# A change to a kernel

A Trainium2 kernel in raw Bass. Each change is traced through the code before it is run; then its result is given, and at the end why.

## The inputs

From the reference program:

~~~python
D_MODEL = 2048
BATCH = 1
SEQ = 256
DEPTH = 1
HEAD_DIM = 128
A_Q_HEADS = 8
A_KV_HEADS = 2
A_WINDOW = 128
A_BLOCK = 128
B_HEADS = 8
GRID_W = 64
B_WIN_R = 8
B_WIN_C = 16
B_QBLK_R = 8
B_QBLK_C = 16
D_FF = 5632
MACARON_W = 0.5
RMS_EPS = 1e-6
NEG_INF = -1e30
A_Q_W = A_Q_HEADS * HEAD_DIM
A_KV_W = A_KV_HEADS * HEAD_DIM
B_W = B_HEADS * HEAD_DIM
IN_PROJ_W = A_Q_W + 2 * A_KV_W + 3 * B_W + 2 * D_MODEL
kernel_name = "hybrid_window_gqa_natten2d_macaron"
_drawn_inputs = setup_inputs
def setup_inputs(seed: int = 0) -> dict:
    key = jax.random.key(seed)
    ks = jax.random.split(key, 20)
    f32 = jnp.float32
    def w(k, shape, fan_in):
        return jax.random.normal(k, shape, f32) * (fan_in ** -0.5)
    def gain(k):
        return 1.0 + 0.05 * jax.random.normal(k, (DEPTH, D_MODEL), f32)
    return {
        "x": jax.random.normal(ks[0], (BATCH, SEQ, D_MODEL), f32),
        "ffn1_pre_g": gain(ks[1]),
        "ffn1_w_in": w(ks[2], (DEPTH, D_MODEL, 2 * D_FF), D_MODEL),
        "ffn1_w_out": w(ks[3], (DEPTH, D_FF, D_MODEL), D_FF),
        "ffn1_post_g": gain(ks[4]),
        "mix_pre_g": gain(ks[5]),
        "w_in": w(ks[6], (DEPTH, D_MODEL, IN_PROJ_W), D_MODEL),
        "b_gate": 0.01 * jax.random.normal(ks[7], (DEPTH, 2 * D_MODEL), f32),
        "sink_a": jax.random.normal(ks[8], (DEPTH, A_Q_HEADS), f32),
        "rpb_b": 0.02 * jax.random.normal(ks[9], (DEPTH, B_HEADS, 2 * B_WIN_R - 1, 2 * B_WIN_C - 1), f32),
        "w_up_a": w(ks[10], (DEPTH, A_Q_W, D_MODEL), A_Q_W),
        "w_up_b": w(ks[11], (DEPTH, B_W, D_MODEL), B_W),
        "w_out": w(ks[12], (DEPTH, D_MODEL, D_MODEL), D_MODEL),
        "mix_post_g": gain(ks[13]),
        "ffn2_pre_g": gain(ks[14]),
        "ffn2_w_in": w(ks[15], (DEPTH, D_MODEL, 2 * D_FF), D_MODEL),
        "ffn2_w_out": w(ks[16], (DEPTH, D_FF, D_MODEL), D_FF),
        "ffn2_post_g": gain(ks[17]),
    }
def setup_inputs(seed=0):
    import zlib
    import numpy as np
    out = dict(_drawn_inputs(seed))
    spreads = {}
    factors = {'b_gate': 8.0, 'rpb_b': 6.602, 'ffn2_post_g': 3.582}
    for name, (base, spread) in spreads.items():
        noise = np.random.default_rng([zlib.crc32(name.encode()), seed]).standard_normal(out[name].shape)
        drawn = base * np.exp(spread * noise) if base else spread * noise
        out[name] = __import__('jax').numpy.asarray(drawn.astype(out[name].dtype))
    for name, factor in factors.items():
        out[name] = (out[name] * factor).astype(out[name].dtype)
    return out
~~~

## The kernel

This version passes the check below. Parts that the changes do not touch are left out, as marked.

~~~python
import concourse.bass as bass
from concourse import mybir
import numpy as np
F32 = mybir.dt.float32
F32R = mybir.dt.float32r
ALU = mybir.AluOpType
ACT = mybir.ActivationFunctionType
AX = mybir.AxisListType
P = 128
SEQ = 256
TT = SEQ // P
D = 2048
DC = D // P
DFF = 5632
FC = DFF // P
NB = 512
QK_BLOCKS = 9
GATE_BLOCKS = 2 * D // NB
A_Q, A_KV, B_H = 8, 2, 8
HD = 128
SCALE = HD ** -0.5
GRID_W, ROWS = 64, SEQ // 64
RPB_C = 31
RPB_USED = 2 * ROWS - 1
PADW = 2 * GRID_W - 1
EPS = 1e-6
RAW = 4
WS = 8
SKEW = 8
UNITS = 24
RPB_FIRST = 32
RPB_EVERY = 36
WARM = 16
FFN_IN_BLOCKS = 2 * DFF // NB
OUT_BLOCKS = D // NB
C_F1IN = 0
C_F1OUT = C_F1IN + FFN_IN_BLOCKS * DC
C_QKV = C_F1OUT + OUT_BLOCKS * FC
C_GATE = C_QKV + QK_BLOCKS * DC
C_UP = C_GATE + GATE_BLOCKS * DC
C_WOUT = C_UP + OUT_BLOCKS * 2 * A_Q
C_F2IN = C_WOUT + OUT_BLOCKS * DC
C_F2OUT = C_F2IN + FFN_IN_BLOCKS * DC
C_END = C_F2OUT + OUT_BLOCKS * FC
B_F1IN = 0
B_F1OUT = B_F1IN + FFN_IN_BLOCKS
B_QKV = B_F1OUT + OUT_BLOCKS
B_GATE = B_QKV + QK_BLOCKS
B_UP = B_GATE + GATE_BLOCKS
B_WOUT = B_UP + 2 * OUT_BLOCKS
B_F2IN = B_WOUT + OUT_BLOCKS
B_F2OUT = B_F2IN + FFN_IN_BLOCKS
B_END = B_F2OUT + OUT_BLOCKS
M_F1 = 0
M_MIX = FFN_IN_BLOCKS // 2
M_F2 = M_MIX + OUT_BLOCKS
QK_HEADS = [(0, 4), (4, 4), (8, 2), (10, 4), (14, 4), (18, 4), (22, 4)]
SLOPES = [2.0 ** (-8.0 * (i + 1) / A_Q) for i in range(A_Q)]
def freed_before(b):
    return b // 2 * TT
def chunks_through(b):
    for first_b, first_c, chunks in ((B_F2OUT, C_F2OUT, FC), (B_F2IN, C_F2IN, DC), (B_WOUT, C_WOUT, DC), (B_UP, C_UP, 8),
                                     (B_QKV, C_QKV, DC), (B_F1OUT, C_F1OUT, FC), (B_F1IN, C_F1IN, DC)):
        if b >= first_b:
            return first_c + (b - first_b + 1) * chunks
def in_second_ring(c):
    return any(n - WS <= c < n or n + WS <= c < n + 2 * WS for n in (C_QKV, C_F2IN))
def slots_of(c):
    return 2 * WS if any(n - WS <= c < n + 2 * WS for n in (C_QKV, C_F2IN)) else WS
def roots_through(norm, t=0):
    return norm + norm // 2 + 1 + (t if norm % 2 else 0)
def unit_tile(u):
    if u < 2 * SKEW:
        return u % SKEW, range(u // SKEW, u // SKEW + 1)
    return u - SKEW, range(TT)
def layer_kernel(nc, x, ffn1_pre_g, ffn1_w_in, ffn1_w_out, ffn1_post_g, mix_pre_g, w_in, b_gate,
# ... lines 77 to 80 left out
    with ctx:
        at = [((nc.sbuf_base + 31) // 32) * 32]
        def place(name, shape, dt, offset=None):
            size = int(np.prod(shape[1:])) * 4
            if offset is None:
                size = -(-size // 32) * 32
                offset = at[0]
                at[0] += size
            return nc.alloc_sbuf_tensor_at(name, shape, dt, offset=offset), offset
        h, _ = place("h", [P, TT, D], F32)
        XH, _ = place("XH", [P, DC, SEQ], F32R)
        XL, o_xl = place("XL", [P, DC, SEQ], F32R)
        MH, o_m = place("MH", [P, FC, SEQ], F32R)
        ML, _ = place("ML", [P, FC, SEQ], F32R)
        raw, _ = place("raw", [P, RAW, 2, NB], F32)
        WH, _ = place("WH", [P, WS, NB], F32R)
        WL, _ = place("WL", [P, WS, NB], F32R)
        tmp, o_tmp = place("tmp", [P, TT, NB], F32)
        YL, o_yl = place("YL", [P, 8, 2, SEQ], F32R)
        ident, _ = place("ident", [P, P], F32)
        gainT, _ = place("gainT", [P, 3 * DC], F32)
        sink, _ = place("sink", [P, A_Q], F32)
        ssq, _ = place("ssq", [P, 6, TT, OUT_BLOCKS], F32)
        ms, _ = place("ms", [P, 6, TT], F32)
        rstd, _ = place("rstd", [P, 6, TT], F32)
        neghalf, _ = place("neghalf", [P, TT], F32)
        smax, _ = place("smax", [P, 16, TT], F32)
        nmax, _ = place("nmax", [P, 16, TT], F32)
        psum_, _ = place("psum_", [P, 16, TT], F32)
        esink, _ = place("esink", [P, 16, TT], F32)
        rinv, _ = place("rinv", [P, 16, TT], F32)
        fg, _ = place("fg", [P, TT, D], F32, o_yl)
        gp_ffn, _ = place("gp_ffn", [P, D], F32, o_xl)
        o = o_m
        QT, _ = place("QT", [P, 26, SEQ], F32, o); o += 26 * SEQ * 4
        V, _ = place("V", [P, TT, 10 * HD], F32, o); o += TT * 10 * HD * 4
        o_gates = o
        gates, _ = place("gates", [P, TT, 2 * D], F32, o); o += TT * 2 * D * 4
        biasB, _ = place("biasB", [P, B_H, TT, SEQ], F32, o)
        YH, _ = place("YH", [P, 8, 2, SEQ], F32R, o); o += 8 * 2 * SEQ * 4
        distA, _ = place("distA", [P, TT, SEQ], F32, o); o += TT * SEQ * 4
        o_mask = o
        maskB, _ = place("maskB", [P, TT, SEQ], F32, o); o += TT * SEQ * 4
        assert o == o_m + 2 * FC * SEQ * 4
        gp_mix, _ = place("gp_mix", [P, D], F32, o_gates)
        EH, _ = place("EH", [P, WS, NB], F32R, o_m)
        EL, _ = place("EL", [P, WS, NB], F32R, o_m + FC * SEQ * 4)
        prob = [place("prob_b", [P, TT, SEQ], F32, o_tmp)[0],
                place("prob_a", [P, TT, SEQ], F32, o_mask)[0]]
        probT, _ = place("probT", [P, TT, SEQ], F32, o_tmp + TT * SEQ * 4)
        rpad, _ = place("rpad", [B_H * RPB_USED, PADW], F32, o_yl)
        xT, _ = place("xT", [P, DC, SEQ], F32, o_yl)
        gainsT, _ = place("gainsT", [P, 3 * DC], F32, o_tmp)
        rscr = nc.dram_tensor("rpb_padded", [B_H * RPB_USED * GRID_W * PADW], F32)
        acc = ctx.enter_context(nc.psum_tensor("acc", [P, 4, NB], F32))
        tp = ctx.enter_context(nc.psum_tensor("tp", [P, 4, NB], F32))
        def weight_hi(c):
            return (EH if in_second_ring(c) else WH)[:, c % WS, :]
        def weight_lo(c):
            return (EL if in_second_ring(c) else WL)[:, c % WS, :]
        def turned(u):
            return tp[:, u % 4, 0:len(unit_tile(u)[1]) * P]
        def unit_of(x, u):
            c, tiles = unit_tile(u)
            return x[:, c, tiles[0] * P:(tiles[-1] + 1) * P]
        def sem(name):
            return ctx.enter_context(nc.semaphore(name))
        xT_landed = [sem(f"xT_landed{i}") for i in range(OUT_BLOCKS)]
        x_landed = [sem(f"x_landed{i}") for i in range(OUT_BLOCKS)]
        raw_landed = [sem(f"raw_landed{i}") for i in range(RAW)]
        gain_landed, sink_landed, post_gain_landed, gate_bias_landed, masks_landed = map(
            sem, ["gain_landed", "sink_landed", "post_gain_landed", "gate_bias_landed", "masks_landed"])
        rpb_landed = [sem(f"rpb_landed{i}") for i in range(B_H)]
        ident_ready, consts_ready, gain_ready, bias_ready = map(
            sem, ["ident_ready", "consts_ready", "gain_ready", "bias_ready"])
        pad_zeroed, pad_landed, pad_stored = map(sem, ["pad_zeroed", "pad_landed", "pad_stored"])
        hi_ready, lo_ready, chunk_done = sem("hi_ready"), sem("lo_ready"), sem("chunk_done")
        half_done = sem("half_done")
        acc_freed = [sem("acc_freed0"), sem("acc_freed1")]
        h_ready, xt_turned, xt_hi, xt_lo = map(sem, ["h_ready", "xt_turned", "xt_hi", "xt_lo"])
        squares_ready, ms_ready, rstd_ready = map(sem, ["squares_ready", "ms_ready", "rstd_ready"])
        m_ready, mt_turned, mt_hi, mt_lo = map(sem, ["m_ready", "mt_turned", "mt_hi", "mt_lo"])
        qt_turned, qt_act, qt_dve = map(sem, ["qt_turned", "qt_act", "qt_dve"])
        scores_done, logits_ready, nmax_ready, exp_ready, prob_ready = map(
            sem, ["scores_done", "logits_ready", "nmax_ready", "exp_ready", "prob_ready"])
        prob_turned, probT_ready, y_done, y_hi, y_lo = map(
            sem, ["prob_turned", "probT_ready", "y_done", "y_hi", "y_lo"])
        sig_ready = sem("sig_ready")
        dve_step = sem("dve_step")
        stored = sem("stored")
        W1I, W1O, WIN, WOUT = ffn1_w_in[0], ffn1_w_out[0], w_in[0], w_out[0]
        W2I, W2O, UPA, UPB = ffn2_w_in[0], ffn2_w_out[0], w_up_a[0], w_up_b[0]
        x_tiles = x.rearrange("b (t p) d -> p (b t) d", p=P)
        out_tiles = out.rearrange("b (t p) d -> p (b t) d", p=P)
        block = ctx.enter_context(nc.Block())
        @block.sync
        def _(sp):
            def load(chunk, weights, chunks, col, more=0):
                for k in range(0, chunks, 2):
                    piece = (chunk + k) // 2
                    if piece >= RAW:
                        sp.wait_ge(lo_ready, 2 * (piece - RAW) + 2 + more)
                    src = weights[k * P:(k + 2) * P, bass.ds(col, NB)].rearrange("(c p) n -> p c n", p=P)
                    sp.dma_start(raw[:, piece % RAW, :, :], src).then_inc(raw_landed[piece % RAW], 16)
            def ffn(c_in, c_out, wi, wo, begun=0):
                if begun:
                    load(c_in + begun, wi[(begun - DC) * P:, :], 2 * DC - begun, DFF)
                    load(c_in + 2 * DC, wi, DC, NB)
                else:
                    load(c_in, wi, DC, 0)
                with sp.Fori(1 if begun else 0, DFF // NB - 1) as i:
                    load(c_in + DC, wi, DC, i * NB + DFF, i * (2 * DC))
                    load(c_in + 2 * DC, wi, DC, i * NB + NB, i * (2 * DC))
                load(c_out - DC, wi, DC, 2 * DFF - NB)
                for b in range(OUT_BLOCKS):
                    load(c_out + b * FC, wo, FC, b * NB)
            sp.dma_start(gainsT[:, :], pre_gains).then_inc(gain_landed, 16)
            for j in range(OUT_BLOCKS):
                sp.dma_start(xT[:, 4 * j:4 * j + 4, :], x_turned[:, 4 * j:4 * j + 4, :]).then_inc(xT_landed[j], 16)
                load(C_F1IN + 2 * j, W1I[2 * j * P:, :], 2, 0)
            load(C_F1IN + 8, W1I[8 * P:, :], 4, 0)
            for j in range(2):
                sp.dma_start(h[:, :, j * NB:(j + 1) * NB], x_tiles[:, :, j * NB:(j + 1) * NB]).then_inc(x_landed[j], 16)
                load(C_F1IN + 12 + 2 * j, W1I[(12 + 2 * j) * P:, :], 2, 0)
            for j in range(2, 4):
                sp.dma_start(h[:, :, j * NB:(j + 1) * NB], x_tiles[:, :, j * NB:(j + 1) * NB]).then_inc(x_landed[j], 16)
                load(C_F1IN + DC + 2 * j - 4, W1I[(2 * j - 4) * P:, :], 2, DFF)
            ffn(C_F1IN, C_F1OUT, W1I, W1O, DC + 4)
            for b in range(QK_BLOCKS + GATE_BLOCKS):
                load(C_QKV + b * DC, WIN, DC, b * NB)
            for u in range(OUT_BLOCKS):
                load(C_UP + u * 16, UPA, 8, u * NB)
                load(C_UP + u * 16 + 8, UPB, 8, u * NB)
            for b in range(OUT_BLOCKS):
                load(C_WOUT + b * DC, WOUT, DC, b * NB)
            ffn(C_F2IN, C_F2OUT, W2I, W2O)
            for t in range(TT):
                for j in range(OUT_BLOCKS):
                    sp.wait_ge(h_ready, (2 * TT + t) * OUT_BLOCKS + j + 1)
                    sp.dma_start(out_tiles[:, t, j * NB:(j + 1) * NB], h[:, t, j * NB:(j + 1) * NB]).then_inc(stored, 16)
            sp.wait_ge(stored, 16 * TT * OUT_BLOCKS)
        @block.gpsimd
        def _(pool):
            pool.memset(ident[:, :], 0.0).then_inc(ident_ready, 1)
            pool.wait_ge(ident_ready, 1)
            pool.affine_select(out=ident[:, :], in_=ident[:, :], compare_op=ALU.not_equal, fill=1.0, base=0,
                               pattern=[[-1, P]], channel_multiplier=1).then_inc(ident_ready, 1)
            pool.dma_start(sink[:, :], sink_a.broadcast_to([P, A_Q])).then_inc(sink_landed, 16)
            def inverse_root(n):
                pool.wait_ge(consts_ready, 1)
                pool.wait_ge(ms_ready, roots_through(n))
                pool.tensor_tensor(rstd[:, n, :], ms[:, n, :], neghalf[:, :], ALU.pow).then_inc(rstd_ready, 1)
            def inverse_root_of(n, t):
                pool.wait_ge(ms_ready, roots_through(n, t))
                pool.tensor_tensor(rstd[:, n, t:t + 1], ms[:, n, t:t + 1], neghalf[:, t:t + 1], ALU.pow).then_inc(rstd_ready, 1)
            inverse_root(0)
            pool.wait_ge(xt_lo, DC)
            pool.memset(rpad[:, :], 0.0).then_inc(pad_zeroed, 1)
            pool.wait_ge(pad_zeroed, 1)
            for hd in range(B_H):
                pool.dma_start(rpad[hd * RPB_USED:(hd + 1) * RPB_USED, GRID_W - 16:GRID_W - 16 + RPB_C],
                               rpb_b[0, hd, 8 - ROWS:7 + ROWS, :]).then_inc(pad_landed, 16)
            pool.wait_ge(pad_landed, 16 * B_H)
            for hd in range(B_H):
                pool.wait_ge(chunk_done, RPB_FIRST + hd * RPB_EVERY)
                rows = slice(hd * RPB_USED, (hd + 1) * RPB_USED)
                pool.dma_start(rscr[:].rearrange("(a c b) -> a c b", c=GRID_W, b=PADW)[rows],
                               rpad[rows, :].unsqueeze(1).broadcast_to([RPB_USED, GRID_W, PADW])).then_inc(pad_stored, 16)
            pool.wait_ge(pad_stored, 16 * B_H)
            pool.wait_ge(chunk_done, C_F1OUT)
            pool.dma_start(gp_ffn[:, :], ffn1_post_g.broadcast_to([P, D])).then_inc(post_gain_landed, 16)
            for t in range(TT):
                inverse_root_of(1, t)
            pool.wait_ge(chunk_done, C_QKV)
            pool.dma_start(distA[:, :, :], alibi_dist.rearrange("(t p) k -> p t k", p=P)).then_inc(masks_landed, 16)
            pool.dma_start(maskB[:, :, :], natten_mask.rearrange("(t p) k -> p t k", p=P)).then_inc(masks_landed, 16)
            inverse_root(2)
            for hd in range(B_H):
                for r in range(ROWS):
                    pool.wait_ge(chunk_done, C_QKV + hd * DC + 12 + 4 * r)
                    half = slice((r % 2) * GRID_W, (r % 2 + 1) * GRID_W)
                    first = (hd * RPB_USED + ROWS - 1 - r) * GRID_W * PADW + GRID_W - 1
                    src = bass.AP(rscr, first, [[PADW - 1, GRID_W], [GRID_W * PADW, ROWS], [1, GRID_W]])
                    dst = biasB[half, hd, r // 2, :].rearrange("p (a b) -> p a b", a=ROWS)
                    pool.dma_start(dst, src).then_inc(rpb_landed[hd], 16)
            for b in range(GATE_BLOCKS):
                pool.wait_ge(chunk_done, C_GATE + b * DC + 2)
                if b:
                    pool.wait_ge(gate_bias_landed, 16 * TT * b)
                cols = slice(b * NB, (b + 1) * NB)
                for t in range(TT):
                    pool.dma_start(gates[:, t, cols], b_gate[:, cols].broadcast_to([P, NB])).then_inc(gate_bias_landed, 16)
            pool.wait_ge(m_ready, TT * OUT_BLOCKS)
            pool.dma_start(gp_mix[:, :], mix_post_g.broadcast_to([P, D])).then_inc(post_gain_landed, 16)
            for t in range(TT):
                inverse_root_of(3, t)
            inverse_root(4)
            pool.wait_ge(chunk_done, C_F2OUT)
            pool.dma_start(gp_ffn[:, :], ffn2_post_g.broadcast_to([P, D])).then_inc(post_gain_landed, 16)
            for t in range(TT):
                inverse_root_of(5, t)
        @block.scalar
        def _(act):
            def split_hi(c, more=0):
                if c % 2 == 0:
                    act.wait_ge(raw_landed[c // 2 % RAW], 16 * (c // 2 // RAW + 1) + more * (16 // (2 * RAW)))
                if c >= WS:
                    act.wait_ge(chunk_done, c - slots_of(c) + 1 + more)
                act.activation(weight_hi(c), raw[:, c // 2 % RAW, c % 2, :], ACT.Copy).then_inc(hi_ready, 1)
            def first_hi(c):
                act.wait_ge(xT_landed[c // 4], 16)
                act.activation(XH[:, c, :], xT[:, c, :], ACT.Copy, scale=gainT[:, c:c + 1]).then_inc(xt_hi, 1)
            def normed_hi(n, u):
                c = unit_tile(u)[0]
# ... lines 295 to 297 left out
            def squares_before(norm, j, t):
                count = TT * OUT_BLOCKS * norm + TT * j + t
                if count >= TT:
                    act.wait_ge(squares_ready, count - TT + 1)
# ... lines 302 to 309 left out
            def silu_gate(b, j, norm, di=0):
# ... lines 311 to 313 left out
                for t in range(TT):
                    act.activation(tmp[:, t, :], acc[:, 2 * (b % 2) + t, :], ACT.Silu,
                                   scale=rstd[:, norm, t:t + 1]).then_inc(acc_freed[b % 2], 1)
            def turned_hi(j, dst, first, di=0):
                act.wait_ge(mt_turned, j + 2 + di)
                for t in range(TT):
                    act.activation(dst[:, bass.ds(first, 4), t * P:(t + 1) * P],
                                   tp[:, t, :].rearrange("p (a b) -> p a b", a=4), ACT.Copy).then_inc(mt_hi, 1)
            def out_squares(b, norm, j):
                act.wait_ge(chunk_done, chunks_through(b))
                for t in range(TT):
                    squares_before(norm, j, t)
                    act.activation(tmp[:, t, :], acc[:, 2 * (b % 2) + t, :], ACT.Square,
                                   accum_out=ssq[:, norm, t, j:j + 1]).then_inc(squares_ready, 1)
# ... lines 328 to 361 left out
            def ffn(c_in, c_out, b_in, b_out, m0, norm, n):
                if n == 0:
                    for c in range(DC):
                        first_hi(c)
                        split_hi(c_in + c)
                        if c >= 14:
                            h_square(0, 0, c - 14)
                    for c in range(DC):
                        split_hi(c_in + DC + c)
                        if c < 6:
                            h_square(0, c // TT + 1, c % TT)
                        if c == 14:
                            silu_gate(b_in, m0, norm)
                    for c in range(DC):
                        split_hi(c_in + 2 * DC + c)
                        if c == 14:
                            turned_hi(m0, MH, 0)
                with act.Fori(1 if n == 0 else 0, DFF // NB - 1) as i:
                    for c in range(DC):
                        split_hi(c_in + DC + c, i * (2 * DC))
                        if c == 8:
                            silu_gate(b_in, m0, norm, i)
                    for c in range(DC):
                        split_hi(c_in + 2 * DC + c, i * (2 * DC))
                        if c == 14:
                            turned_hi(m0, MH, i * 4, i)
                last = DFF // NB - 1
                for c in range(DC):
                    split_hi(c_out - DC + c)
                    if c == 8:
                        silu_gate(b_out - 2, m0 + last, norm)
                for b in range(OUT_BLOCKS):
                    for c in range(FC):
                        split_hi(c_out + b * FC + c)
                        if b == 0 and c == 14:
                            turned_hi(m0 + last, MH, 4 * last)
                        if b and c == 8:
                            out_squares(b_out + b - 1, norm + 1, b - 1)
            def copy_qt(q, first, k):
                act.wait_ge(qt_turned, q + 1)
                act.activation(QT[:, first:first + k, 0:P], tp[:, 2, 0:k * P].rearrange("p (a b) -> p a b", a=k),
                               ACT.Copy).then_inc(qt_act, 1)
            def exps(n, hd, a_head):
                act.wait_ge(nmax_ready, n + 1)
                if a_head:
                    act.activation(esink[:, n, :], nmax[:, n, :], ACT.Exp, bias=sink[:, hd:hd + 1]).then_inc(exp_ready, 1)
                for t in range(TT):
                    act.activation(prob[n % 2][:, t, :], prob[n % 2][:, t, :], ACT.Exp, bias=nmax[:, n, t:t + 1],
                                   accum_out=psum_[:, n, t:t + 1]).then_inc(exp_ready, 1)
            def copy_probT(n):
                act.wait_ge(prob_turned, n + 1)
                if n:
                    act.wait_ge(y_done, n)
                act.activation(probT[:, :, :], tp[:, 1, :].rearrange("p (a b) -> p a b", a=TT),
                               ACT.Copy).then_inc(probT_ready, 1)
            def split_y_hi(n, hd, a):
                act.wait_ge(y_done, n + 1)
                act.activation(YH[:, hd, a, :], tp[:, 2, 0:SEQ], ACT.Copy).then_inc(y_hi, 1)
            def finish_heads(c, g):
                if c == 2:
# ... lines 422 to 425 left out
            def sigmoids(u):
                for side in range(2):
                    b = B_GATE + side * OUT_BLOCKS + u
                    act.wait_ge(acc_freed[b % 2], freed_before(b) + TT)
                    for t in range(TT):
                        g = gates[:, t, side * D + u * NB:side * D + (u + 1) * NB]
                        act.activation(g, g, ACT.Sigmoid).then_inc(sig_ready, 1)
            act.wait_ge(ident_ready, 2)
            act.activation(neghalf[:, :], ident[:, 0:TT], ACT.Copy, scale=0.0, bias=-0.5).then_inc(consts_ready, 1)
            act.wait_ge(mt_lo, 1)
            ffn(C_F1IN, C_F1OUT, B_F1IN, B_F1OUT, M_F1, 0, 0)
            enter(1, C_QKV, B_QKV - 1)
            for b in range(1, QK_BLOCKS):
                for c in range(DC):
                    split_hi(C_QKV + b * DC + c)
                    if c == 12 and b - 1 < len(QK_HEADS):
                        copy_qt(b - 1, *QK_HEADS[b - 1])
            act.wait_ge(sink_landed, 16)
            for g in range(GATE_BLOCKS):
                for c in range(DC):
                    split_hi(C_GATE + g * DC + c)
                    if g:
                        finish_heads(c, g - 1)
                    if c == 9:
                        exps(2 * g, g, False)
                    if c == 11:
# ... lines 452 to 475 left out
        def _(dve):
            steps = [0]
            def done(ins):
                steps[0] += 1
                ins.then_inc(dve_step, 1)
                dve.wait_ge(dve_step, steps[0])
            def split_lo(c, more=0):
                dve.wait_ge(hi_ready, c + 1 + more)
                dve.tensor_tensor(weight_lo(c), raw[:, c // 2 % RAW, c % 2, :],
                                  weight_hi(c).bitcast(F32), ALU.subtract).then_inc(lo_ready, 1)
            def first_lo(c):
                dve.wait_ge(xt_hi, c + 1)
                dve.scalar_tensor_tensor(out=XL[:, c, :], in0=xT[:, c, :], scalar=gainT[:, c:c + 1],
                                         in1=XH[:, c, :].bitcast(F32), op0=ALU.mult, op1=ALU.subtract).then_inc(xt_lo, 1)
# ... lines 490 to 495 left out
            def mean_square(norm):
                done(dve.reduce_sum(ms[:, norm, :], ssq[:, norm, :, :], AX.X))
                dve.tensor_scalar(ms[:, norm, :], ms[:, norm, :], 1.0 / D, EPS, ALU.mult, ALU.add).then_inc(ms_ready, 1)
            def mean_square_of(norm, t):
                dve.wait_ge(squares_ready, TT * OUT_BLOCKS * norm + TT * (OUT_BLOCKS - 1) + t + 1)
                done(dve.reduce_sum(ms[:, norm, t:t + 1], ssq[:, norm, t, :], AX.X))
                dve.tensor_scalar(ms[:, norm, t:t + 1], ms[:, norm, t:t + 1], 1.0 / D, EPS, ALU.mult, ALU.add).then_inc(ms_ready, 1)
            def gate_times_up(b, norm, di=0):
                dve.wait_ge(chunk_done, chunks_through(b) + 2 * DC * di)
                dve.wait_ge(acc_freed[(b - 1) % 2], freed_before(b - 1) + TT + 2 * di)
                dve.wait_ge(rstd_ready, roots_through(norm))
                for t in range(TT):
                    dve.scalar_tensor_tensor(out=tmp[:, t, :], in0=acc[:, 2 * (b % 2) + t, :],
                                             scalar=rstd[:, norm, t:t + 1], in1=tmp[:, t, :],
                                             op0=ALU.mult, op1=ALU.mult).then_inc(acc_freed[b % 2], 1)
            def turned_lo(j, hi, lo, first, di=0):
                for t in range(TT):
                    dve.wait_ge(mt_hi, TT * j + t + 1 + TT * di)
# ... lines 514 to 517 left out
            def times_post_gain(b, n, j, gp, weight, t):
                dve.wait_ge(post_gain_landed, 16 * (n + 1))
                dve.wait_ge(squares_ready, TT * OUT_BLOCKS * (2 * n + 1) + TT * j + t + 1)
                dve.scalar_tensor_tensor(out=fg[:, t, j * NB:(j + 1) * NB], in0=acc[:, 2 * (b % 2) + t, :],
                                         scalar=weight, in1=gp[:, j * NB:(j + 1) * NB],
                                         op0=ALU.mult, op1=ALU.mult).then_inc(acc_freed[b % 2], 1)
            def block_times_post_gain(b, n, j, gp, weight):
                dve.wait_ge(chunk_done, chunks_through(b))
                for t in range(TT):
                    times_post_gain(b, n, j, gp, weight, t)
# ... lines 528 to 533 left out
            def scaled(b_last, n, t):
                dve.wait_ge(acc_freed[(b_last - 1) % 2], freed_before(b_last - 1) + TT)
                dve.wait_ge(acc_freed[b_last % 2], freed_before(b_last) + t + 1)
                dve.wait_ge(rstd_ready, roots_through(2 * n + 1, t))
            def update_h(n, t, j):
# ... lines 539 to 579 left out
            def ffn(c_in, c_out, b_in, b_out, m0, norm, n):
                if n == 0:
                    for c in range(DC):
                        first_lo(c)
                        split_lo(c_in + c)
                    for c in range(DC):
                        split_lo(c_in + DC + c)
                        if c == 8:
                            dve.wait_ge(squares_ready, TT * OUT_BLOCKS)
                            mean_square(0)
                    for c in range(DC):
                        split_lo(c_in + 2 * DC + c)
                        if c == 8:
                            gate_times_up(b_in + 1, norm)
                        if c == 14:
                            turned_lo(m0, MH, ML, 0)
                with dve.Fori(1 if n == 0 else 0, DFF // NB - 1) as i:
                    for c in range(DC):
                        split_lo(c_in + DC + c, i * (2 * DC))
                    for c in range(DC):
                        split_lo(c_in + 2 * DC + c, i * (2 * DC))
                        if c == 8:
                            gate_times_up(b_in + 1, norm, i)
                        if c == 14:
                            turned_lo(m0, MH, ML, i * 4, i)
                last = DFF // NB - 1
                for c in range(DC):
                    split_lo(c_out - DC + c)
                for b in range(OUT_BLOCKS):
                    for c in range(FC):
                        split_lo(c_out + b * FC + c)
                        if b == 0 and c == 8:
                            gate_times_up(b_out - 1, norm)
                        if b == 0 and c == 14:
                            turned_lo(m0 + last, MH, ML, 4 * last)
                        if b and c == 8:
                            block_times_post_gain(b_out + b - 1, n, b - 1, gp_ffn, 0.5)
            def read_qkv(q):
                b = B_QKV + q
                dve.wait_ge(chunk_done, chunks_through(b))
                if q == 0:
                    dve.wait_ge(rstd_ready, roots_through(2))
                else:
                    dve.wait_ge(qt_turned, min(q, len(QK_HEADS)))
                for t in range(TT):
                    a, r = acc[:, 2 * (b % 2) + t, :], rstd[:, 2, t:t + 1]
                    if q in (0, 1, 3, 4):
                        dve.tensor_scalar(tmp[:, t, :], a, r, SCALE, ALU.mult, ALU.mult).then_inc(acc_freed[b % 2], 1)
                    elif q in (5, 6):
                        dve.tensor_scalar(tmp[:, t, :], a, r, None, ALU.mult).then_inc(acc_freed[b % 2], 1)
                    elif q == 2:
                        half = A_KV * HD
                        dve.tensor_scalar(tmp[:, t, 0:half], a[:, 0:half], r, None, ALU.mult)
                        dve.tensor_scalar(V[:, t, 0:half], a[:, half:2 * half], r, None, ALU.mult).then_inc(acc_freed[b % 2], 1)
                    else:
                        v0 = A_KV * HD + (q - 7) * NB
                        dve.tensor_scalar(V[:, t, v0:v0 + NB], a, r, None, ALU.mult).then_inc(acc_freed[b % 2], 1)
            def mask_bias(hd):
                dve.wait_ge(masks_landed, 32)
                dve.wait_ge(rpb_landed[hd], 16 * ROWS)
                dve.tensor_tensor(biasB[:, hd, :, :], biasB[:, hd, :, :], maskB[:, :, :], ALU.add).then_inc(bias_ready, 1)
            def copy_qt(q, first, k):
                dve.wait_ge(qt_turned, q + 1)
                dve.tensor_copy(QT[:, first:first + k, P:2 * P],
                                tp[:, 3, 0:k * P].rearrange("p (a b) -> p a b", a=k)).then_inc(qt_dve, 1)
            def read_gate(g):
                b = B_GATE + g
                dve.wait_ge(chunk_done, chunks_through(b))
                dve.wait_ge(gate_bias_landed, 16 * TT * (g + 1))
                for t in range(TT):
                    o = gates[:, t, g * NB:(g + 1) * NB]
                    dve.scalar_tensor_tensor(out=o, in0=acc[:, 2 * (b % 2) + t, :], scalar=rstd[:, 2, t:t + 1], in1=o,
                                             op0=ALU.mult, op1=ALU.add).then_inc(acc_freed[b % 2], 1)
            def logits(n, hd, a_head):
                dve.wait_ge(scores_done, n + 1)
                if n >= 2:
                    dve.wait_ge(prob_turned, n - 1)
                else:
                    dve.wait_ge(qt_turned, len(QK_HEADS))
                    dve.wait_ge(bias_ready, B_H)
                s = tp[:, 3 if a_head else 0, :].rearrange("p (t k) -> p t k", t=TT)
                if a_head:
                    dve.scalar_tensor_tensor(out=prob[n % 2][:, :, :], in0=distA[:, :, :], scalar=-SLOPES[hd], in1=s,
                                             op0=ALU.mult, op1=ALU.add).then_inc(logits_ready, 1)
                else:
                    dve.tensor_tensor(prob[n % 2][:, :, :], s, biasB[:, hd, :, :], ALU.add).then_inc(logits_ready, 1)
                dve.wait_ge(logits_ready, n + 1)
                done(dve.reduce_max(smax[:, n, :], prob[n % 2][:, :, :], AX.X))
                if a_head:
                    dve.tensor_scalar(nmax[:, n, :], smax[:, n, :], sink[:, hd:hd + 1], -1.0, ALU.max, ALU.mult).then_inc(nmax_ready, 1)
                else:
                    dve.tensor_scalar(nmax[:, n, :], smax[:, n, :], -1.0, None, ALU.mult).then_inc(nmax_ready, 1)
            def probabilities(n, hd, a_head):
                dve.wait_ge(exp_ready, 5 * hd + (5 if a_head else 2))
                if a_head:
                    done(dve.tensor_tensor(psum_[:, n, :], psum_[:, n, :], esink[:, n, :], ALU.add))
                done(dve.reciprocal(rinv[:, n, :], psum_[:, n, :]))
                for t in range(TT):
                    dve.tensor_scalar(prob[n % 2][:, t, :], prob[n % 2][:, t, :], rinv[:, n, t:t + 1], None, ALU.mult).then_inc(prob_ready, 1)
            def split_y_lo(n, hd, a):
                dve.wait_ge(y_hi, n + 1)
                dve.tensor_tensor(YL[:, hd, a, :], tp[:, 2, 0:SEQ], YH[:, hd, a, :].bitcast(F32),
                                  ALU.subtract).then_inc(y_lo, 1)
            def mix_a(u):
# ... lines 684 to 688 left out
                for t in range(TT):
                    dve.tensor_tensor(tmp[:, t, :], acc[:, 2 * (b % 2) + t, :], gates[:, t, u * NB:(u + 1) * NB],
                                      ALU.mult).then_inc(acc_freed[b % 2], 1)
            def mix_b(u):
                b = B_UP + 2 * u + 1
                dve.wait_ge(chunk_done, chunks_through(b))
                for t in range(TT):
                    g = gates[:, t, D + u * NB:D + (u + 1) * NB]
                    dve.tensor_tensor(g, acc[:, 2 * (b % 2) + t, :], g, ALU.mult).then_inc(acc_freed[b % 2], 1)
                for x in (b - 1, b):
                    dve.wait_ge(acc_freed[x % 2], freed_before(x) + TT)
                for t in range(TT):
                    g = gates[:, t, D + u * NB:D + (u + 1) * NB]
                    dve.tensor_tensor(tmp[:, t, :], tmp[:, t, :], g, ALU.add).then_inc(m_ready, 1)
            dve.wait_ge(gain_landed, 16)
            dve.tensor_copy(gainT[:, :], gainsT[:, :]).then_inc(mt_lo, 1)
            dve.wait_ge(mt_lo, 1)
            ffn(C_F1IN, C_F1OUT, B_F1IN, B_F1OUT, M_F1, 0, 0)
            enter(1, C_QKV, B_QKV - 1, gp_ffn, 0.5)
            for b in range(1, QK_BLOCKS):
                for c in range(DC):
                    split_lo(C_QKV + b * DC + c)
                    if c == 8:
                        read_qkv(b - 1)
                    if c == 12 and b - 1 < len(QK_HEADS):
                        copy_qt(b - 1, *QK_HEADS[b - 1])
                    if b >= 2 and c == 14:
                        mask_bias(b - 2)
            dve.wait_ge(sink_landed, 16)
            dve.wait_ge(masks_landed, 32)
            for g in range(GATE_BLOCKS):
                for c in range(DC):
                    split_lo(C_GATE + g * DC + c)
                    if c == 4 and g == 0:
                        mask_bias(B_H - 1)
# ... lines 724 to 774 left out
        def _(pe):
            def half(c, b, t, hi, lo, first, last):
                a, tok = acc[:, 2 * (b % 2) + t, :], slice(t * P, (t + 1) * P)
                pe.matmul(a, hi[:, tok], weight_hi(c), start=first, stop=False)
                pe.matmul(a, hi[:, tok], weight_lo(c), start=False, stop=False)
                return pe.matmul(a, lo[:, tok], weight_hi(c), start=False, stop=last)
            def chunk(c, b, hi, lo, first, last, more=0):
                pe.wait_ge(lo_ready, c + 1 + more)
                for t in range(TT):
                    mm = half(c, b, t, hi, lo, first, last)
                mm.then_inc(chunk_done, 1)
            def skewed_block(c0, b, chunks, hi, lo, n):
                acc_free(b)
                for c in range(chunks - SKEW):
                    chunk(c0 + c, b, hi[:, c, :], lo[:, c, :], c == 0, False)
                for c in range(chunks - SKEW, chunks):
                    pe.wait_ge(lo_ready, c0 + c + 1)
                    mm = half(c0 + c, b, 0, hi[:, c, :], lo[:, c, :], c == 0, c == chunks - 1)
                mm.then_inc(half_done, 1)
                for c in range(chunks - SKEW, chunks):
                    if n and c == chunks - 1:
                        for u in range(4):
                            turn_h(n, u)
                    half(c0 + c, b, 1, hi[:, c, :], lo[:, c, :], c == 0, c == chunks - 1).then_inc(chunk_done, 1)
            def acc_free(b, di=0):
                if freed_before(b):
                    pe.wait_ge(acc_freed[b % 2], freed_before(b) + 2 * di)
            def turn_h(n, u):
                c, tiles = unit_tile(u)
# ... lines 804 to 806 left out
                for k, t in enumerate(tiles):
                    tr = pe.transpose(tp[:, u % 4, k * P:(k + 1) * P], h[:, t, c * P:(c + 1) * P], ident[:, :])
                tr.then_inc(xt_turned, 1)
            def first_block(c0, b):
                acc_free(b)
# ... lines 812 to 836 left out
            def turn_m(j, di=0):
                pe.wait_ge(mt_lo, 1 + TT * j + TT * di)
                for t in range(TT):
                    for a in range(4):
                        tr = pe.transpose(tp[:, t, a * P:(a + 1) * P], tmp[:, t, a * P:(a + 1) * P], ident[:, :])
                tr.then_inc(mt_turned, 1)
            def ffn(c_in, c_out, b_in, b_out, m0, n):
                acc_free(b_in + 1)
                with pe.Fori(0, DFF // NB - 1) as i:
                    b = b_in + 1
                    for c in range(DC):
                        chunk(c_in + DC + c, b, XH[:, c, :], XL[:, c, :], c == 0, c == DC - 1, i * (2 * DC))
                    b = b_in + 2
                    acc_free(b, i)
                    for c in range(DC):
                        if c == 5:
                            pe.wait_ge(acc_freed[(b - 1) % 2], freed_before(b - 1) + TT + 2 * i)
                            turn_m(m0, i)
                        chunk(c_in + 2 * DC + c, b, XH[:, c, :], XL[:, c, :], c == 0, c == DC - 1, i * (2 * DC))
                last = DFF // NB - 1
                b = b_out - 1
                acc_free(b)
                for c in range(DC):
                    chunk(c_out - DC + c, b, XH[:, c, :], XL[:, c, :], c == 0, c == DC - 1)
                for j in range(OUT_BLOCKS - 1):
                    b = b_out + j
                    acc_free(b)
                    for c in range(FC):
                        if j == 0 and c == 0:
                            pe.wait_ge(mt_lo, 1 + TT * (m0 + last))
                        if j == 0 and c == 5:
                            pe.wait_ge(acc_freed[(b - 1) % 2], freed_before(b - 1) + TT)
                            turn_m(m0 + last)
                        if j == 0 and c == 4 * last:
                            pe.wait_ge(mt_lo, 1 + TT * (m0 + last + 1))
                        chunk(c_out + j * FC + c, b, MH[:, c, :], ML[:, c, :], c == 0, c == FC - 1)
                skewed_block(c_out + (OUT_BLOCKS - 1) * FC, b_out + OUT_BLOCKS - 1, FC, MH, ML, n)
            def turn_qk(q, k):
                b = B_QKV + q
                pe.wait_ge(acc_freed[b % 2], freed_before(b) + TT)
                if q:
                    pe.wait_ge(qt_act, q)
                    pe.wait_ge(qt_dve, q)
                for t in range(TT):
                    for a in range(k):
                        tr = pe.transpose(tp[:, 2 + t, a * P:(a + 1) * P], tmp[:, t, a * P:(a + 1) * P], ident[:, :])
                tr.then_inc(qt_turned, 1)
            def scores(n, qi, ki, bank):
                if n == 0:
                    pe.wait_ge(qt_act, len(QK_HEADS))
                    pe.wait_ge(qt_dve, len(QK_HEADS))
                if n >= 2:
                    pe.wait_ge(logits_ready, n - 1)
                for t in range(TT):
                    mm = pe.matmul(tp[:, bank, t * SEQ:(t + 1) * SEQ], QT[:, qi, t * P:(t + 1) * P], QT[:, ki, :],
                                   start=True, stop=True)
                mm.then_inc(scores_done, 1)
            def turn_prob(n):
                pe.wait_ge(prob_ready, TT * (n + 1))
                if n:
                    pe.wait_ge(probT_ready, n)
                for kt in range(TT):
                    for t in range(TT):
                        o = kt * SEQ + t * P
                        tr = pe.transpose(tp[:, 1, o:o + P], prob[n % 2][:, t, kt * P:(kt + 1) * P], ident[:, :])
                tr.then_inc(prob_turned, 1)
            def weighted_values(n, v0):
                if n == 0:
                    for b in (B_GATE - 2, B_GATE - 1):
                        pe.wait_ge(acc_freed[b % 2], freed_before(b) + TT)
                pe.wait_ge(probT_ready, n + 1)
                if n:
                    pe.wait_ge(y_lo, n)
                for kt in range(TT):
                    mm = pe.matmul(tp[:, 2, 0:SEQ], V[:, kt, v0:v0 + HD], probT[:, kt, :], start=kt == 0, stop=kt == TT - 1)
                mm.then_inc(y_done, 1)
            pe.wait_ge(ident_ready, 2)
            for k in range(WARM):
                tr = pe.transpose(tp[:, 3, 0:P], ident[:, :], ident[:, :])
            tr.then_inc(mt_turned, 1)
            first_block(C_F1IN, B_F1IN)
            ffn(C_F1IN, C_F1OUT, B_F1IN, B_F1OUT, M_F1, 1)
            enter(1, C_QKV, B_QKV)
            for j in range(1, QK_BLOCKS):
                acc_free(B_QKV + j)
                for c in range(DC):
                    if c == 3 and j - 1 < len(QK_HEADS):
                        turn_qk(j - 1, QK_HEADS[j - 1][1])
                    chunk(C_QKV + j * DC + c, B_QKV + j, XH[:, c, :], XL[:, c, :], c == 0, c == DC - 1)
            for g in range(GATE_BLOCKS):
                acc_free(B_GATE + g)
                for c in range(DC):
                    if c == 0:
                        scores(2 * g, 10 + g, 18 + g, 0)
                        scores(2 * g + 1, g, 8 + g // 4, 3)
                    if c == 7:
                        turn_prob(2 * g)
                    if c == 9:
                        turn_prob(2 * g + 1)
                    if c == 10:
                        weighted_values(2 * g, (A_KV + g) * HD)
                    if c == 13:
                        weighted_values(2 * g + 1, g // 4 * HD)
# ... lines 940 to 968 left out
INPUTS = ["x", "ffn1_pre_g", "ffn1_w_in", "ffn1_w_out", "ffn1_post_g", "mix_pre_g", "w_in", "b_gate", "sink_a",
# ... lines 970 to 978 left out
def kernel(**inputs):
# ... lines 980 to 989 left out
    args = [nc.dram_tensor(n, a.shape, mybir.dt.from_np(a.dtype), kind="ExternalInput").ap() for n, a in arrays.items()]
    out = nc.dram_tensor("out_h", (1, SEQ, D), F32, kind="ExternalOutput").ap()
# ... lines 992 to 995 left out
~~~

## The check

Each version is built for the chip and then run in the instruction-level simulator with its race detector on. The run must end, and the outputs must be finite and agree with the reference within bounds. A version can fail by a data race, a semaphore race, a deadlock, NaN or inf, wrong values, a read of memory that it has not written, or a refusal by the build. The simulator fills memory that was never written with NaN and refuses most reads of bytes that still belong to an earlier tile. The race detector takes semaphore waits and drains, with what follows from them, as order. Queue order serves between TensorE's matmuls and transposes, except in the row-tile case below; on another engine it does not order a compute instruction's write after an earlier compute instruction's read, whatever the distance. It also counts as data races, when nothing orders them, two engines on one PSUM bank and 32-partition quadrant, reads included; two matmuls from different row tiles of one tiling mode into one bank and quadrant; and two Pool instructions in which different Q7 cores both read or both write the same 16 partitions, the cores being counted from each operand's start partition. A wait on an engine's compute instruction covers its earlier compute instructions. Most reads of SBUF or PSUM bytes last written under another tensor's name are refused, padding included.

## Change 1, to the kernel above

~~~diff
--- before.py
+++ after.py
@@ -112,7 +112,7 @@
         fg, _ = place("fg", [P, TT, D], F32, o_yl)
         gp_ffn, _ = place("gp_ffn", [P, D], F32, o_xl)
         o = o_m
-        QT, _ = place("QT", [P, 26, SEQ], F32, o); o += 26 * SEQ * 4
+        QT, _ = place("QT", [P, 26 * SEQ], F32, o); o += 26 * SEQ * 4
         V, _ = place("V", [P, TT, 10 * HD], F32, o); o += TT * 10 * HD * 4
         o_gates = o
         gates, _ = place("gates", [P, TT, 2 * D], F32, o); o += TT * 2 * D * 4
@@ -131,6 +131,8 @@
         rpad, _ = place("rpad", [B_H * RPB_USED, PADW], F32, o_yl)
         xT, _ = place("xT", [P, DC, SEQ], F32, o_yl)
         gainsT, _ = place("gainsT", [P, 3 * DC], F32, o_tmp)
+        Zq, _ = place("Zq", [P, TT, NB], F32, o_yl + 4096)
+        qscr = nc.dram_tensor("turned_heads", [TT * P * NB], F32)
         rscr = nc.dram_tensor("rpb_padded", [B_H * RPB_USED * GRID_W * PADW], F32)
         acc = ctx.enter_context(nc.psum_tensor("acc", [P, 4, NB], F32))
         tp = ctx.enter_context(nc.psum_tensor("tp", [P, 4, NB], F32))
@@ -143,6 +145,9 @@
         def unit_of(x, u):
             c, tiles = unit_tile(u)
             return x[:, c, tiles[0] * P:(tiles[-1] + 1) * P]
+        def head_turned(hd):
+            first, k = [g for g in QK_HEADS if g[0] <= hd][-1]
+            return QT[:, first * SEQ:(first + k) * SEQ].rearrange("p (i a s) -> p a i s", i=TT * 4, a=k)[:, hd - first, :, :]
         def sem(name):
             return ctx.enter_context(nc.semaphore(name))
         xT_landed = [sem(f"xT_landed{i}") for i in range(OUT_BLOCKS)]
@@ -160,7 +165,7 @@
         h_ready, xt_turned, xt_hi, xt_lo = map(sem, ["h_ready", "xt_turned", "xt_hi", "xt_lo"])
         squares_ready, ms_ready, rstd_ready = map(sem, ["squares_ready", "ms_ready", "rstd_ready"])
         m_ready, mt_turned, mt_hi, mt_lo = map(sem, ["m_ready", "mt_turned", "mt_hi", "mt_lo"])
-        qt_turned, qt_act, qt_dve = map(sem, ["qt_turned", "qt_act", "qt_dve"])
+        qt_turned, qt_stored, qt_landed = map(sem, ["qt_turned", "qt_stored", "qt_landed"])
         scores_done, logits_ready, nmax_ready, exp_ready, prob_ready = map(
             sem, ["scores_done", "logits_ready", "nmax_ready", "exp_ready", "prob_ready"])
         prob_turned, probT_ready, y_done, y_hi, y_lo = map(
@@ -175,6 +180,20 @@
         block = ctx.enter_context(nc.Block())
         @block.sync
         def _(sp):
+            def store_heads(q):
+                k = QK_HEADS[q][1]
+                sp.wait_ge(qt_turned, TT * (q + 1))
+                if q:
+                    sp.wait_ge(qt_landed, 64 * q)
+                dst = qscr[0:TT * P * k * HD].rearrange("(t p f) -> p t f", t=TT, p=P)
+                sp.dma_start(dst, Zq[:, :, 0:k * HD]).then_inc(qt_stored, 16)
+            def fetch_heads(q):
+                first, k = QK_HEADS[q]
+                sp.wait_ge(qt_stored, 16 * (q + 1))
+                for j in range(4):
+                    src = bass.AP(qscr, j * k * 32, [[k * HD, 32], [32 * k * HD, TT * 4], [1, k * 32]])
+                    dst = QT[32 * j:32 * j + 32, first * SEQ:(first + k) * SEQ].rearrange("p (i f) -> p i f", i=TT * 4)
+                    sp.dma_start(dst, src).then_inc(qt_landed, 16)
             def load(chunk, weights, chunks, col, more=0):
                 for k in range(0, chunks, 2):
                     piece = (chunk + k) // 2
@@ -207,7 +226,13 @@
                 load(C_F1IN + DC + 2 * j - 4, W1I[(2 * j - 4) * P:, :], 2, DFF)
             ffn(C_F1IN, C_F1OUT, W1I, W1O, DC + 4)
             for b in range(QK_BLOCKS + GATE_BLOCKS):
-                load(C_QKV + b * DC, WIN, DC, b * NB)
+                if 2 <= b < 2 + len(QK_HEADS):
+                    store_heads(b - 2)
+                    load(C_QKV + b * DC, WIN, 4, b * NB)
+                    fetch_heads(b - 2)
+                    load(C_QKV + b * DC + 4, WIN[4 * P:, :], DC - 4, b * NB)
+                else:
+                    load(C_QKV + b * DC, WIN, DC, b * NB)
             for u in range(OUT_BLOCKS):
                 load(C_UP + u * 16, UPA, 8, u * NB)
                 load(C_UP + u * 16 + 8, UPB, 8, u * NB)
@@ -397,10 +422,6 @@
                             turned_hi(m0 + last, MH, 4 * last)
                         if b and c == 8:
                             out_squares(b_out + b - 1, norm + 1, b - 1)
-            def copy_qt(q, first, k):
-                act.wait_ge(qt_turned, q + 1)
-                act.activation(QT[:, first:first + k, 0:P], tp[:, 2, 0:k * P].rearrange("p (a b) -> p a b", a=k),
-                               ACT.Copy).then_inc(qt_act, 1)
             def exps(n, hd, a_head):
                 act.wait_ge(nmax_ready, n + 1)
                 if a_head:
@@ -438,8 +459,6 @@
             for b in range(1, QK_BLOCKS):
                 for c in range(DC):
                     split_hi(C_QKV + b * DC + c)
-                    if c == 12 and b - 1 < len(QK_HEADS):
-                        copy_qt(b - 1, *QK_HEADS[b - 1])
             act.wait_ge(sink_landed, 16)
             for g in range(GATE_BLOCKS):
                 for c in range(DC):
@@ -619,8 +638,6 @@
                 dve.wait_ge(chunk_done, chunks_through(b))
                 if q == 0:
                     dve.wait_ge(rstd_ready, roots_through(2))
-                else:
-                    dve.wait_ge(qt_turned, min(q, len(QK_HEADS)))
                 for t in range(TT):
                     a, r = acc[:, 2 * (b % 2) + t, :], rstd[:, 2, t:t + 1]
                     if q in (0, 1, 3, 4):
@@ -634,14 +651,20 @@
                     else:
                         v0 = A_KV * HD + (q - 7) * NB
                         dve.tensor_scalar(V[:, t, v0:v0 + NB], a, r, None, ALU.mult).then_inc(acc_freed[b % 2], 1)
+                if q < len(QK_HEADS):
+                    turn_heads(q)
+            def turn_heads(q):
+                b, k = B_QKV + q, QK_HEADS[q][1]
+                dve.wait_ge(acc_freed[b % 2], freed_before(b) + TT)
+                if q:
+                    dve.wait_ge(qt_stored, 16 * q)
+                for t in range(TT):
+                    dve.transpose(Zq[:, t, 0:k * HD].rearrange("p (j a s) -> p a j s", j=4, a=k),
+                                  tmp[:, t, 0:k * HD].rearrange("p (a j s) -> p a j s", a=k, j=4)).then_inc(qt_turned, 1)
             def mask_bias(hd):
                 dve.wait_ge(masks_landed, 32)
                 dve.wait_ge(rpb_landed[hd], 16 * ROWS)
                 dve.tensor_tensor(biasB[:, hd, :, :], biasB[:, hd, :, :], maskB[:, :, :], ALU.add).then_inc(bias_ready, 1)
-            def copy_qt(q, first, k):
-                dve.wait_ge(qt_turned, q + 1)
-                dve.tensor_copy(QT[:, first:first + k, P:2 * P],
-                                tp[:, 3, 0:k * P].rearrange("p (a b) -> p a b", a=k)).then_inc(qt_dve, 1)
             def read_gate(g):
                 b = B_GATE + g
                 dve.wait_ge(chunk_done, chunks_through(b))
@@ -655,7 +678,6 @@
                 if n >= 2:
                     dve.wait_ge(prob_turned, n - 1)
                 else:
-                    dve.wait_ge(qt_turned, len(QK_HEADS))
                     dve.wait_ge(bias_ready, B_H)
                 s = tp[:, 3 if a_head else 0, :].rearrange("p (t k) -> p t k", t=TT)
                 if a_head:
@@ -710,8 +732,6 @@
                     split_lo(C_QKV + b * DC + c)
                     if c == 8:
                         read_qkv(b - 1)
-                    if c == 12 and b - 1 < len(QK_HEADS):
-                        copy_qt(b - 1, *QK_HEADS[b - 1])
                     if b >= 2 and c == 14:
                         mask_bias(b - 2)
             dve.wait_ge(sink_landed, 16)
@@ -871,24 +891,13 @@
                             pe.wait_ge(mt_lo, 1 + TT * (m0 + last + 1))
                         chunk(c_out + j * FC + c, b, MH[:, c, :], ML[:, c, :], c == 0, c == FC - 1)
                 skewed_block(c_out + (OUT_BLOCKS - 1) * FC, b_out + OUT_BLOCKS - 1, FC, MH, ML, n)
-            def turn_qk(q, k):
-                b = B_QKV + q
-                pe.wait_ge(acc_freed[b % 2], freed_before(b) + TT)
-                if q:
-                    pe.wait_ge(qt_act, q)
-                    pe.wait_ge(qt_dve, q)
-                for t in range(TT):
-                    for a in range(k):
-                        tr = pe.transpose(tp[:, 2 + t, a * P:(a + 1) * P], tmp[:, t, a * P:(a + 1) * P], ident[:, :])
-                tr.then_inc(qt_turned, 1)
             def scores(n, qi, ki, bank):
                 if n == 0:
-                    pe.wait_ge(qt_act, len(QK_HEADS))
-                    pe.wait_ge(qt_dve, len(QK_HEADS))
+                    pe.wait_ge(qt_landed, 64 * len(QK_HEADS))
                 if n >= 2:
                     pe.wait_ge(logits_ready, n - 1)
                 for t in range(TT):
-                    mm = pe.matmul(tp[:, bank, t * SEQ:(t + 1) * SEQ], QT[:, qi, t * P:(t + 1) * P], QT[:, ki, :],
+                    mm = pe.matmul(tp[:, bank, t * SEQ:(t + 1) * SEQ], head_turned(qi)[:, 4 * t:4 * t + 4, :], head_turned(ki),
                                    start=True, stop=True)
                 mm.then_inc(scores_done, 1)
             def turn_prob(n):
@@ -920,8 +929,6 @@
             for j in range(1, QK_BLOCKS):
                 acc_free(B_QKV + j)
                 for c in range(DC):
-                    if c == 3 and j - 1 < len(QK_HEADS):
-                        turn_qk(j - 1, QK_HEADS[j - 1][1])
                     chunk(C_QKV + j * DC + c, B_QKV + j, XH[:, c, :], XL[:, c, :], c == 0, c == DC - 1)
             for g in range(GATE_BLOCKS):
                 acc_free(B_GATE + g)
~~~

### Trace

1. Hunks in order.
   - QT becomes [P, 26*SEQ], the same 26624 bytes at o_m.
   - Zq [P, 2, 512] F32 is added at o_yl+4096, and a DRAM scratch qscr of 131072 elements is added.
   - head_turned is a view of QT.
   - Semaphores qt_act and qt_dve give way to qt_stored and qt_landed.
   - SP gains store_heads and fetch_heads, and its QKV/gate load loop is split for b = 2..8.
   - copy_qt leaves ACT and DVE. read_qkv loses its qt_turned wait and gains turn_heads.
   - logits loses its qt_turned wait.
   - turn_qk leaves PE. scores waits for qt_landed and reads head_turned.

2. Does the index arithmetic put each element in its place? A DVE transpose works in 32x32 blocks. The input order is (a, j, s), and the output address is j*k*32 + a*32 + s. So Zq[32i+r, t, j*32k+32a+s] = tmp[32i+s, t, 128a+32j+r].
   - The store puts partition p of tile t at (128t+p)*128k.
   - The fetch for j reads `j * k * 32` plus r*128k, plus i'*32*128k, plus f. With i' = 4t+i this is row 128t+32i+r, columns (a, s). It lands in QT[32j+r, first*256 + i'*32k + 32a + s].
   - For q=0, k=4: 8 runs of 128 elements make 1024 = 4*256. For q=2, k=2: 8*64 = 512 = 2*256. For q=6, first=22: the end is 26*256 = 6656, the tensor's end.
   - head_turned takes "p (i a s)" with i=8 and fixed a, giving [128, 8, 32], token 32i'+s, with head dimension 32j+r on partitions. `4 * t:4 * t + 4` is 128 tokens. Head 9 selects group (8,2), a=1; head 18 selects (18,4). The values agree.

3. Are the operands legal? The transpose reads and writes SBUF fp32 on 128 partitions with three free dims of equal shape (k, 4, 32). Innermost runs are 32, and partitions come from dim 0 only. The Trainium skill's vector page gives 32x32 blocks and an SBUF result, which fits; it does not say how many free dims the builder takes.
   - The matmul operands are [128,4,32] stationary and [128,8,32] moving, into 256 columns of one bank. Counts are 128 and 256. The later dims step inside the partition.
   - DMA sides have contiguous last dims, and partitions only in dim 0. `[32 * k * HD, TT * 4]` is on the DRAM side. The largest fetch has 256 runs, far below the descriptor limit.

4. Does the removed wait `dve.wait_ge(qt_turned, min(q, ...))` leave tmp unprotected? read_qkv(q) writes tmp after turn_heads(q-1) read it on the same engine, and DVE queue order does not settle that.
   - For q=1: turn_heads(0) is issued in loop b=1 after split_lo at c=8. split_lo for c=9..15 of that block follows on DVE.
   - PE's chunk 15 of block 1 has `pe.wait_ge(lo_ready, c + 1 + more)`, which covers earlier DVE instructions. Then `mm.then_inc(chunk_done, 1)`.
   - read_qkv(1), in loop b=2, starts with `dve.wait_ge(chunk_done, chunks_through(b))`, through all of block 1. So the transposes finished.
   - The same chain holds for q=4 and q=6. read_qkv(7) and (8) write V, not tmp. The wait was redundant with this chain.

5. Is tmp written before the transpose reads it? `dve.wait_ge(acc_freed[b % 2], freed_before(b) + TT)` waits for both tiles' increments. At q=2 the tmp write carries none, but the following V write does, and the wait covers the earlier instruction. tmp columns 0:256 are exactly what k=2 reads.

6. Is Zq reused safely? turn_heads(q) waits `qt_stored, 16 * q`: store q-1 has read Zq. store_heads(q) waits `qt_turned, TT * (q + 1)`, so both tiles are written. For q=0 the bytes belonged to fg.
   - update_h reads are partly left out, but fg is consumed by DVE in enter, before loop b=1. XH and XL for block 0 depend on the new h. Earlier DVE work is also covered through lo_ready of the block-0 chunks, as far as it precedes their split; read_qkv(0) waits for block 0's chunk_done.
   - The unseen position of update_h is bounded by the normalisation of h that block 0 consumes.
   - rpad takes 508 bytes at o_yl, below 4096. xT is long consumed.

7. Does YL collide with a Zq still being stored? Zq spans bytes 4096..8191, YL heads 2 and 3. split_y_lo waits y_hi, after y_done, after PE's scores with `qt_landed, 64 * len(QK_HEADS)`. The last fetch was issued after qt_stored 112. The last Zq read is finished. YL is then written under its own name.

8. QT shares o_m with MH and EH. EH is 16384 bytes, and chunks C_QKV+8..15 sit there. The first QT write follows qt_stored 16, which follows qt_turned, which follows read_qkv(0)'s wait for block 0's end. PE has read EH by then, and its lo_ready waits cover DVE's reads. All 26 heads' columns on all four partition groups are written as QT before scores reads them. V begins at 26624, past QT.

9. Scratch and semaphore counts. fetch 0 waits qt_stored 16. store 1 waits qt_landed 64, so fetch 0's reads of qscr are complete before the overwrite. At q=3 the waits are 192 and 64; at q=6, qt_landed 384 before store 6, then 448 at PE.
   - Can four fetches of one group be confused with later ones? Fetch q+1 follows store q+1, which needs 64*(q+1), so each threshold is the full total issued. Likewise only one store is outstanding. No wait can be met by a mixture.

10. Does SP stall the loads into a cycle? store_heads(0) sits before block 2's loads; SP has already issued blocks 0 and 1. DVE needs split_lo through c=8 of block 1 and chunk_done of block 0, neither needing block 2. turn_heads(0) waits nothing from SP.
    - At q=1, DVE in loop b=2 needs block 2 loads and qt_stored 16. SP issued store 0 first, loaded 4 chunks, then waited for qt_stored only, then the other 12. Their lo_ready waits are for pieces four back, which are DVE work before read_qkv(1) or able to run after it.
    - For the last, store 6 at b=8 needs loop b=7, whose loads are issued. Fetch 6 precedes 12 chunks of block 8, all before PE reaches gate 0. No cycle appears.
    - `load(..., 4, ...)` and `WIN[4 * P:, :]` with 12 chunks keep the piece numbers: chunks 0..3, then 4..15.

11. logits loses its wait. prob_b overlays tmp, probT its second half. logits(0) has `dve.wait_ge(scores_done, n + 1)`; PE reached that only after qt_landed 448, hence after all qt_turned increments. ACT's probT write is later still. bias_ready still guards maskB before prob_a.

12. PSUM: with turn_qk gone, tp banks 2 and 3 are first rewritten by scores (3) and weighted_values (2). Their earlier readers are the normalisation in enter, whose XH/XL results block 0 needed, and PE waited for those. Lines 452 to 475, 724 to 774 and 940 to 968 are left out; whether one names a removed semaphore cannot be seen. finish_heads is partly left out as well.

13. Weighing: no race, count or index fault survived. The riskiest new access is the tmp rewrite by read_qkv(q) after the transpose; the lo_ready wait in chunk followed by read_qkv's chunk_done wait closes it. Residual doubt lies with the builder's treatment of a multi-dim DVE transpose and of 3-D matmul operands. The forecast is that the version passes.

Verdict before the run: it passes the check (chance of passing: 77 in 100).

### Result

The version was refused by the build.

~~~text
AssertionError: matmul: the stationary operand (lhsT) lowers to [[6656, 128], [128, 4], [1, 32]], which must be a [K, M] pattern with exactly one free dimension (got 3 dims including the partition dim); slice or rearrange lhsT so its free dims merge (the compiler back end: "RHS AP can only have one free dimension")
  line 999, in kernel: layer_kernel(nc, *args, out)
  line 794, in layer_kernel: @block.tensor
  line 937, in _: scores(2 * g, 10 + g, 18 + g, 0)
  line 900, in scores: mm = pe.matmul(tp[:, bank, t * SEQ:(t + 1) * SEQ], head_turned(qi)[:, 4 * t:4 * t + 4, :], head_turned(ki),
~~~

## Trying a fix

The message refuses lhsT of `scores`, whose pattern is partition step 6656 over 128, then 4 blocks at step 128 and 32 elements at step 1. `head_turned(10)` selects group (10, 4): with order (i, a, s), one head's 32-token blocks lie k*32 = 128 elements apart, so `[:, 4 * t:4 * t + 4, :]` cannot merge. The change's QT layout, written by `fetch_heads`, set this off. Step 3 accepted that operand, though lhsT may have only one free dimension. A repair can make the free dims of a head's 128 tokens merge into one. Fetching each head separately supplies that: block i' goes to offset 32i' of the head's 256 columns, through a source of only three dims. Counts on `qt_landed` then become 64 per head. The contiguous view also serves the moving operand; the DVE transposes stay.

~~~diff
--- before.py
+++ after.py
@@ -147,6 +147,5 @@
             return x[:, c, tiles[0] * P:(tiles[-1] + 1) * P]
         def head_turned(hd):
-            first, k = [g for g in QK_HEADS if g[0] <= hd][-1]
-            return QT[:, first * SEQ:(first + k) * SEQ].rearrange("p (i a s) -> p a i s", i=TT * 4, a=k)[:, hd - first, :, :]
+            return QT[:, hd * SEQ:(hd + 1) * SEQ]
         def sem(name):
             return ctx.enter_context(nc.semaphore(name))
@@ -185,5 +184,5 @@
                 sp.wait_ge(qt_turned, TT * (q + 1))
                 if q:
-                    sp.wait_ge(qt_landed, 64 * q)
+                    sp.wait_ge(qt_landed, 64 * QK_HEADS[q][0])
                 dst = qscr[0:TT * P * k * HD].rearrange("(t p f) -> p t f", t=TT, p=P)
                 sp.dma_start(dst, Zq[:, :, 0:k * HD]).then_inc(qt_stored, 16)
@@ -192,7 +191,8 @@
                 sp.wait_ge(qt_stored, 16 * (q + 1))
                 for j in range(4):
-                    src = bass.AP(qscr, j * k * 32, [[k * HD, 32], [32 * k * HD, TT * 4], [1, k * 32]])
-                    dst = QT[32 * j:32 * j + 32, first * SEQ:(first + k) * SEQ].rearrange("p (i f) -> p i f", i=TT * 4)
-                    sp.dma_start(dst, src).then_inc(qt_landed, 16)
+                    for a in range(k):
+                        src = bass.AP(qscr, (j * k + a) * 32, [[k * HD, 32], [32 * k * HD, TT * 4], [1, 32]])
+                        dst = QT[32 * j:32 * j + 32, (first + a) * SEQ:(first + a + 1) * SEQ].rearrange("p (i s) -> p i s", i=TT * 4)
+                        sp.dma_start(dst, src).then_inc(qt_landed, 16)
             def load(chunk, weights, chunks, col, more=0):
                 for k in range(0, chunks, 2):
@@ -894,9 +894,9 @@
             def scores(n, qi, ki, bank):
                 if n == 0:
-                    pe.wait_ge(qt_landed, 64 * len(QK_HEADS))
+                    pe.wait_ge(qt_landed, 64 * sum(QK_HEADS[-1]))
                 if n >= 2:
                     pe.wait_ge(logits_ready, n - 1)
                 for t in range(TT):
-                    mm = pe.matmul(tp[:, bank, t * SEQ:(t + 1) * SEQ], head_turned(qi)[:, 4 * t:4 * t + 4, :], head_turned(ki),
+                    mm = pe.matmul(tp[:, bank, t * SEQ:(t + 1) * SEQ], head_turned(qi)[:, t * P:(t + 1) * P], head_turned(ki),
                                    start=True, stop=True)
                 mm.then_inc(scores_done, 1)
~~~

Both operands become plain [128, 128] and [128, 256] slices, so the refusal should go. Each group now issues 4k fetches; before store q their total is 64 times its first head, and `scores` waits for 64*26 = 1664. Every threshold is the full total issued, and the last head ends at 6656. The remaining risk is a hidden fault: the multi-dim DVE transpose was accepted while its block was traced, but its values are untested. Chance of passing: 77 in 100.

The patched version passed the check.

The run confirms that the build accepts both operands and that the outputs agree, which also bears out the transpose's values; the patched version was not run on a chip. The patch cures the fault for the check: a head's tokens now lie together. It keeps the DVE transposes and the trip through `qscr`. It gives up the long runs: 104 fetches in place of 28, each run 32 elements instead of `k * 32`.

## Why change 1 failed

The rule comes from the build: the stationary operand of a matmul may have only one free dimension. Two free dims count as one where the outer step equals the inner step times the inner count.

Before the change each head had its own 256 columns of `QT`, so `QT[:, qi, t * P:(t + 1) * P]` was one contiguous run of a head's tokens.

On a chip. The build refuses this version, so no program exists and nothing reaches a chip.

The trace in hindsight. Step 3 went wrong. It wrote "The matmul operands are [128,4,32] stationary and [128,8,32] moving", counted 128 and 256 elements, noted that later dims step inside the partition, and closed on that. No line or rule supported two free dims in a stationary operand. Step 2 had already set out the interleaved layout, from which the steps could be read. The removed line showed an accepted form, with a plain token slice. Step 13 named "3-D matmul operands" as residual doubt but left the forecast at a pass.

Step 3 also put doubt on the DVE transpose's several free dims; the patched version keeps those views on both sides of `dve.transpose` and passes.

To carry over. When a layout change alters the view given to a matmul as its stationary operand, write out its step and count per dim and check that the free dims merge into one: an outer step must equal the inner step times the inner count.
